# A change to a kernel

A Trainium2 kernel in raw Bass. Each change is traced through the code before it is run; then its result is given, and at the end why.

## The inputs

From the reference program:

~~~python
D_MODEL = 2048
BATCH = 1
SEQ = 512
DEPTH = 1
DEC_BATCH = 8
DEC_SEQ = 4
PAST_LEN = 4096
PAGE_SIZE = 128
S5_WIDTH = D_MODEL // 2
S5_GROUP = 16
S5_GROUPS = S5_WIDTH // S5_GROUP
S5_STATE = 64
DT_MIN = 1e-3
DT_MAX = 1e-1
POOL_WIDTH = D_MODEL // 2
POOL_WINDOWS = (2, 4, 8, 16)
POOL_GROUPS = len(POOL_WINDOWS)
POOL_GROUP_WIDTH = POOL_WIDTH // POOL_GROUPS
POOL_BUF = max(POOL_WINDOWS) - 1
IN_WIDTH = S5_WIDTH + POOL_WIDTH + 2 * D_MODEL
PEER_KEYS = 128
PEER_EXPERTS = PEER_KEYS * PEER_KEYS
PEER_HEADS = 8
PEER_QDIM = 256
PEER_HALF = PEER_QDIM // 2
PEER_TOPK = 16
PEER_BLOCK = 128
N_MOD = 6
EPS = 1e-6
kernel_name = "hybrid_s5_pool_peer_adaln_step"
~~~

The reference program's inputs, by name, type and shape:

~~~text
x_prompt: float32 [1, 512, 2048]
x_sample: float32 [8, 4, 2048]
state_s5_re: float32 [1, 8, 64, 64]
state_s5_im: float32 [1, 8, 64, 64]
state_pool: float32 [1, 8, 15, 1024]
c_prompt: float32 [1, 2048]
c_sample: float32 [8, 2048]
w_ada: float32 [1, 2048, 12288]
b_ada: float32 [1, 12288]
g_norm1: float32 [1, 2048]
g_norm2: float32 [1, 2048]
w_in: float32 [1, 2048, 6144]
s5_a_re: float32 [1, 64, 64]
s5_a_im: float32 [1, 64, 64]
s5_log_dt: float32 [1, 64]
s5_b_re: float32 [1, 64, 64, 16]
s5_b_im: float32 [1, 64, 64, 16]
s5_c_re: float32 [1, 64, 16, 64]
s5_c_im: float32 [1, 64, 16, 64]
s5_d: float32 [1, 1024]
w_glu: float32 [1, 1024, 1024]
b_glu: float32 [1, 1024]
w_pool: float32 [1, 4, 256, 256]
pool_scale: float32 [1, 1024]
w_proj_a: float32 [1, 1024, 2048]
w_proj_b: float32 [1, 1024, 2048]
w_out: float32 [1, 2048, 2048]
peer_wq: float32 [1, 2048, 2048]
peer_keys: float32 [1, 8, 2, 128, 128]
peer_u: float32 [1, 16384, 2048]
peer_v: float32 [1, 16384, 2048]
g_final: float32 [2048]
~~~

## The kernel

This version passes the check below. Parts that the changes do not touch are left out, as marked.

~~~python
import math
from contextlib import ExitStack, contextmanager
import numpy as np
import concourse.bass as bass
from concourse import mybir
F32 = mybir.dt.float32
U32 = mybir.dt.uint32
ALU = mybir.AluOpType
ACT = mybir.ActivationFunctionType
AX = mybir.AxisListType
P = 128
D = 2048
KD = D // P
T = 512
SEQS, STEPS = 8, 4
NS = SEQS * STEPS
N = T + NS
HALF = N // 2
ROWT = T // P + 1
W = D // 2
KW = W // P
G, GC, ST = 64, 16, 64
L = 64
CHUNKS = T // L
NB, NA = 4, 8
BUF = 15
WINDOWS = (2, 4, 8, 16)
MODS = 6 * KD
SH1, SC1, GT1, SH2, SC2, GT2 = (KD * i for i in range(6))
C9 = 1 + SEQS
HEADS, TOPK = 8, 16
SLOTS = HEADS * TOPK
SUMS = 4 * 16 + 12 * 4
EPS = 1e-6
LOW = -3.0e38
TWO_PI = (6.28125, 1.9350051879882812e-3, 3.019916e-7)
ROUND = 12582912.0
SLAB = 2048
RING = 0
HT = RING + 4 * SLAB
MG = HT + KD * N
UA = MG + KD * N
UB = UA + KW * N
E = UB + KW * N
BB = E + 7168
CT = BB + 2048
US = CT + 2048
PH = US + 512
MOD = PH + 4096 + C9
CON = MOD + MODS * C9
NCON = 128 + 16 + 64 + 32 + 1
BT = CON + NCON
VT = BT + MODS
CS = VT + 56
AB = CS + KD * C9
CR = AB + 64
HL = CR + 64
H0 = HL + 64
SS = H0 + 512
AT = SS + 8 + ROWT
UX = AT + 256
ID2 = UX + 8
AR = ID2 + 2 * 256
ARENA = AR + 128
X1 = UA
XN = X1 + ROWT * D
KT = PH
PICK = KT + 1160
BEST = PH + 2048
ID = [BEST + (ROWT + t) * 256 for t in range(3)] + [ID2, ID2 + 256]
S5_PAIR = 4 + 4 + KD
WQ_PAIR = S5_PAIR + 4 * (CHUNKS + 1) + 1 + 2 + 1 + 3 * KD + 2
SEMS = """consts_in c_in vec_in s5par_in h0_in c_zeroed c_weights_in b_weights_in x_in wpool_in pool_in keys_in
# ... lines 74 to 79 left out
    def __init__(self, start=0):
        self.n, self.i, self.per = start, None, 0
    def step(self, k=1):
        self.n += k
        return self.value()
    def value(self):
        return self.n if self.i is None else self.n + self.i * self.per
class Own:
    def __init__(self, eng, sem, start=0):
        self.eng, self.sem, self.count = eng, sem, Count(start)
    def did(self, instruction):
        instruction.then_inc(self.sem, 1)
        self.count.step()
    def settle(self):
        self.eng.wait_ge(self.sem, self.count.value())
    def then(self, instruction):
        self.did(instruction)
        self.settle()
@contextmanager
def loop(eng, times, *counts):
    starts = [c.n for c, _ in counts]
    with eng.Fori(0, times) as i:
        for c, per in counts:
            c.i, c.per = i, per
        yield i
    for k, ((c, per), n) in enumerate(zip(counts, starts)):
        assert c.n - n == per, (k, c.n - n, per)
        c.n, c.i = n + per * times, None
def bc(ap, axis, count):
    ap = ap.unsqueeze(axis)
    shape = list(ap.shape)
    shape[axis] = count
    return ap.to_broadcast(shape)
def at(start, n):
    return bass.ds(start, n)
def layer(nc, i_, o_):
    with ExitStack() as ctx:
        A = ctx.enter_context(nc.sbuf_tensor("arena", [P, ARENA], F32))
        ps = ctx.enter_context(nc.psum_tensor("banks", [P, 4096], F32))
        s = {n: ctx.enter_context(nc.semaphore(n)) for n in SEMS}
        ring_full = [ctx.enter_context(nc.semaphore(f"ring_full{j}")) for j in range(4)]
        u_full = [ctx.enter_context(nc.semaphore(f"u_full{j}")) for j in range(4)]
        v_full = [ctx.enter_context(nc.semaphore(f"v_full{j}")) for j in range(4)]
        def V(off, n):
            return A[:, off:off + n]
        def V3(off, a, b):
            return V(off, a * b).rearrange("p (a b) -> p a b", a=a)
        def V4(off, a, b, c):
            return V(off, a * b * c).rearrange("p (a b c) -> p a b c", a=a, b=b)
# ... lines 129 to 135 left out
        ada_rows = V(AR, 128)
        ss, rstd = V(SS, ROWT), V(SS + 8, ROWT)
        bank = [ps[:, 512 * j:512 * j + 512] for j in range(8)]
        ACC, ADA, YB = (bank[0], bank[1]), bank[2], bank[7]
        PAIR = ((bank[3], bank[4]), (bank[5], bank[6]))
        slab16 = [V3(RING + SLAB * j, 16, 128) for j in range(4)]
        slab8 = [V3(RING + SLAB * j, 8, 256) for j in range(4)]
# ... lines 143 to 146 left out
        BBT = (V3(BB, NA, 128), V3(BB + 1024, NA, 128))
        CTT = (V3(CT, NA, 128), V3(CT + 1024, NA, 128))
        ustage = V3(US, NA, L)
        W1, W2, W3, W4 = (V(PH + 512 * j, 512) for j in range(4))
        HB = [(V(PH + 2048 + 1024 * j, 512), V(PH + 2560 + 1024 * j, 512)) for j in range(2)]
        abr, abi, crr, cri, hlr, hli = (V(AB + 32 * j, 32) for j in range(6))
        h0 = (V(H0, 256), V(H0 + 256, 256))
        c_rows, vec_rows, par_rows = MG, MG + D, MG + D + 256
# ... lines 155 to 158 left out
        x1, xn = V3(X1, ROWT, D), V3(XN, ROWT, D)
# ... lines 160 to 179 left out
        def _(sp):
            def blocks(name):
                return i_[name].rearrange("(k p) n -> p k n", p=P)
# ... lines 183 to 185 left out
            def load_rows():
                sp.dma_start(x1[:, 0:4, :], i_["x_prompt"].rearrange("b (t p) d -> (b p) t d", p=P)
                             ).then_inc(s["x_in"], 16)
                for r in range(4):
                    sp.dma_start(A[32 * r:32 * r + 32, X1 + 4 * D:X1 + 5 * D],
                                 i_["x_sample"].rearrange("s t d -> (s t) d")).then_inc(s["x_in"], 16)
            def laps(times, slots, base):
                total = sum(x[4] for x in slots)
                read = [sum(x[4] for x in slots[:j + 1]) for j in range(len(slots))]
                def one(i, finished):
                    for j, (w, cols, m0, step, _) in enumerate(slots):
                        if finished[j] is not None:
                            sp.wait_ge(s["product_done"], finished[j])
                        sp.dma_start((slab16 if cols == 128 else slab8)[j],
                                     w[:, :, at((i * step + m0) * cols, cols)]).then_inc(ring_full[j], 16)
                one(0, history)
                if times > 1:
                    with sp.Fori(1, times) as i:
                        one(i, [i * total + (base - total + r) for r in read])
                for j, r in enumerate(read):
                    history[j] = base + (times - 1) * total + r
                return base + times * total
            def pairs(w, m0, mods, cols=128, products=2):
                return [(w, cols, m0, 2, products), (w_ada, 128, mods, 2, 1),
                        (w, cols, m0 + 1, 2, products), (w_ada, 128, mods + 1, 2, 1)]
            load_rows()
            b = laps(8, [(w_ada, 128, j, 4, 1) for j in range(4)], 0)
            b = laps(4, pairs(w_in, 0, GT1), b + 1)
            b = laps(4, pairs(w_in, 8, GT1 + 8), b)
            b = laps(8, pairs(w_in, 32, SH2), b)
            b = laps(1, [(w_glu, 256, j, 4, 4) for j in range(4)], b)
            sp.wait_ge(s["s5_done"], 1)
            sp.dma_start(A[0:SEQS * BUF, E:E + W], i_["state_pool"].rearrange("s r c -> (s r) c")
                         ).then_inc(s["pool_in"], 16)
            sp.dma_start(wpool, i_["w_pool"].rearrange("g (k p) n -> p (g k) n", p=P)).then_inc(s["wpool_in"], 16)
            b += 2 * KW
            b = laps(4, pairs(w_pb, 0, SC2, 256, 4), b)
            b = laps(8, [(w_in, 128, 16, 2, 2), (w_ada, 128, SC2 + 8, 1, 1),
                         (w_in, 128, 17, 2, 2), (w_pa, 256, 0, 1, 4)], b)
            b = laps(1, pairs(w_out, 0, GT2), b)
            sp.wait_ge(s["merged_ready"], 1)
            load_rows()
            b = laps(7, pairs(w_out, 2, GT2 + 2), b)
            b = laps(8, [(w_q, 128, j, 2, 2) for j in range(2)], b + 1)
            for t in range(ROWT):
                sp.wait_ge(s["fin_row"], t + 1)
                if t < 4:
                    sp.dma_start(o_["y_prompt"].rearrange("b (t p) d -> (b p) t d", p=P)[:, t, :], x1[:, t, :]
                                 ).then_inc(s["fin_out"], 16)
                else:
                    sp.dma_start(o_["y_sample"].rearrange("s t d -> (s t) d"), A[0:NS, X1 + 4 * D:X1 + 5 * D]
                                 ).then_inc(s["fin_out"], 16)
            sp.wait_ge(s["fin_out"], 16 * ROWT)
        @block.gpsimd
        def _(pool):
# ... lines 241 to 287 left out
            side = {"u": (i_["peer_u"], ubuf, uix, u_full, s["u_used"]),
                    "v": (i_["peer_v"], vbuf, vix, v_full, s["v_used"])}
            def gather(kind, r, column, early=False):
                table, buf, stage, full, freed = side[kind]
                if early:
                    buf = ubuf1
                pool.wait_ge(freed, used[kind].step())
                nc.gpsimd.tensor_copy(stage[:, r:r + 1], column).then_inc(s["idx_staged"], 1)
                pool.wait_ge(s["idx_staged"], staged.step())
                pool.sem_inc(s["pool_stood"], 1)
                nc.gpsimd.indirect_dma_start(
                    buf[r], None, table, bass.IndirectOffsetOnAxis(ap=stage[:, r:r + 1], axis=0),
                ).then_inc(full[r], 16)
            heads = Count()
            with loop(pool, HEADS - 1, (staged, TOPK), (used["u"], TOPK), (heads, 1)) as hd:
                pool.wait_ge(s["head_ready"], heads.step())
                for k in range(TOPK):
                    gather("u", k % 4, ids[0][:, at(hd * TOPK + k, 1)], early=True)
            pool.wait_ge(s["head_ready"], heads.step())
            for k in range(TOPK):
                gather("u", k % 4, ids[0][:, SLOTS - TOPK + k:SLOTS - TOPK + k + 1])
            dma(gfin, i_["g_final"].partition_broadcast(P)).then_inc(s["gfinal_in"], 16)
            for t in range(1, 4):
                with loop(pool, HEADS, (staged, 2 * TOPK), (used["u"], TOPK), (used["v"], TOPK), (heads, 1)) as hd:
                    pool.wait_ge(s["head_ready"], heads.step())
                    for k in range(TOPK):
                        gather("u", k % 4, ids[t][:, at(hd * TOPK + k, 1)])
                        gather("v", k % 4, ids[t - 1][:, at(hd * TOPK + k, 1)])
            pool.wait_ge(s["idx_ready"], 1)
            with loop(pool, 8, (staged, 20), (used["u"], 4), (used["v"], 16)) as i:
                for r in range(4):
# ... lines 319 to 325 left out
        def _(pe):
# ... lines 327 to 330 left out
            def turn(items):
                pe.wait_ge(s["pair_free"], pairs.step())
                for out, in_ in items:
                    last = nc.tensor.transpose(out, in_, ident[0:in_.shape[0], 0:in_.shape[0]])
                last.then_inc(s["pair_full"], 1)
            def pair():
                return PAIR[pairs.n % 2]
            def arrived(j):
                pe.wait_ge(ring_full[j], lap.value() * 16 + 16)
            def product(weights, src, blocks, halves=(0, 1)):
                for h in halves:
                    pe.wait_ge(s["acc_free"], acc.step())
                    for n, (w, k) in enumerate(zip(weights, blocks)):
                        last = mm(ACC[h][:, 0:HALF], w, src[:, k, HALF * h:HALF * h + HALF],
                                  start=n == 0, stop=n == len(blocks) - 1)
                    last.then_inc(s["product_done"], 1)
            def main16(j, src, halves=(0, 1)):
                if 0 in halves:
                    arrived(j)
                product([slab16[j][:, k, :] for k in range(16)], src, range(16), halves)
            def main8(j, src):
                arrived(j)
                for m in range(2):
                    product([slab8[j][:, k, 128 * m:128 * m + 128] for k in range(8)], src, range(8))
            def ada_turn():
                pe.wait_ge(s["ada_free"], ada_.step())
                return mm(ADA[:, 128:128 + C9], ada_rows, fold[:, 0:C9], start=True, stop=True)
            def ada(j):
                arrived(j)
                ada_turn()
                for k in range(KD):
                    q = k % 4
                    last = mm(ADA[32 * q:32 * q + C9, 0:128], cT[:, k, :], slab16[j][:, k, :],
                              start=k < 4, stop=k >= KD - 4)
                last.then_inc(s["product_done"], 1)
            pe.wait_ge(s["consts_in"], 16)
            pe.wait_ge(s["silu_done"], 1)
            X, Z = pair()
            turn([(X[:, C9 * k:C9 * k + C9], A[0:C9, c_rows + 128 * k:c_rows + 128 * k + 128]) for k in range(KD)])
            pe.wait_ge(s["vec_in"], 96)
            X, Z = pair()
            turn([(X[:, 0:MODS], A[0:MODS, vec_rows:vec_rows + 128]),
                  (Z[:, 0:56], A[0:56, vec_rows + 128:vec_rows + 256])])
            pe.wait_ge(s["rows_laid"], 1)
            X, Z = pair()
            turn([(X[:, 32 * k:32 * k + 32], A[0:32, par_rows + 128 * k:par_rows + 128 * k + 128])
                  for k in range(3)])
            pe.wait_ge(s["h0_in"], 64)
            X, Z = pair()
            turn([((X, Z)[k][:, 128 * u:128 * u + 128], h0_rows[k][:, u, :]) for k in range(2) for u in range(2)])
            pe.wait_ge(s["col_ready"], 1)
            mm(ADA[:, 0:128], ada_rows, ada_rows, start=True, stop=True)
            with loop(pe, 8, (lap, 1), (ada_, 4)):
                for j in range(4):
                    ada(j)
                lap.step()
            ada_turn().then_inc(s["product_done"], 1)
            pe.wait_ge(s["c_weights_in"], 16 * 16)
            for k in range(2):
                X, Z = pair()
                turn([((X, Z)[a // 4][:, 128 * (a % 4):128 * (a % 4) + 128], c_wide[k][:, a, :]) for a in range(NA)])
            pe.wait_ge(s["bb_ready"], 1)
            for k in range(2):
                X, Z = pair()
                turn([((X, Z)[a // 4][:, 128 * (a % 4):128 * (a % 4) + 128],
                       b_wide[k][:, 4 * a:4 * a + 4, :].rearrange("p a b -> p (a b)")) for a in range(NA)])
            def rows_to_columns(src):
                for k in range(KD):
                    X, Z = pair()
                    turn([(X[:, 128 * t:128 * t + 128] if t < 4 else Z[:, 0:128],
                           src[:, t, 128 * k:128 * k + 128]) for t in range(ROWT)])
            def columns_to_rows(src, wide):
                for k in range(KD):
                    X, Z = pair()
                    turn([(X[:, 128 * t:128 * t + 128], src[:, k, 128 * t:128 * t + 128]) for t in range(4)]
                         + [(Z[:, 0:128], wide[:, k, :])])
# ... lines 407 to 415 left out
            def s5_in(b, n):
                X, Z = pair()
                pe.wait_ge(s["pair_free"], pairs.step())
                for k, out in enumerate((X, Z)):
                    for a in range(NA):
                        last = mm(out[:, n * a:n * a + n], BBT[k][32 * b:32 * b + 32, a, :],
                                  ustage[32 * b:32 * b + 32, a, 0:n], start=True, stop=True)
                last.then_inc(s["pair_full"], 1)
            def s5_out(b, n):
                pe.wait_ge(s["h_ready"], h_in.step())
                if b == 0:
                    pe.wait_ge(s["y_free"], yfree.step())
                hr, hi = HB[b % 2]
                for a in range(NA):
                    out = YB[32 * b:32 * b + 32, n * a:n * a + n]
                    mm(out, CTT[0][:, a, 32 * b:32 * b + 32], hr[:, n * a:n * a + n], start=True, stop=False)
                    last = mm(out, CTT[1][:, a, 32 * b:32 * b + 32], hi[:, n * a:n * a + n], start=False, stop=True)
                last.then_inc(s["y_done"], 1)
            stages = Count()
            def chunk(after):
                for b in range(NB):
                    if b < NB - 1:
                        s5_in(b + 1, L)
                    else:
                        pe.wait_ge(s["staged"], stages.step())
                        s5_in(0, after)
                    main16(2 * (b // 2), hT, (b % 2,))
                    if b % 2:
                        ada(2 * (b // 2) + 1)
                    s5_out(b, L)
                lap.step()
# ... lines 447 to 456 left out
            X, Z = pair()
# ... lines 458 to 460 left out
            for c0, n in ((T - BUF, BUF), (T, NS)):
                X, Z = pair()
# ... lines 463 to 469 left out
            X, Z = pair()
# ... lines 471 to 488 left out
                main16(2, hT)
                main8(3, yaT)
                lap.step()
            pe.wait_ge(s["merged_ready"], 1)
            with loop(pe, 8, (lap, 1), (acc, 4), (ada_, 2)):
                for j in (0, 2):
                    main16(j, mT)
                    ada(j + 1)
                lap.step()
            ada_turn().then_inc(s["product_done"], 1)
            pe.wait_ge(s["expand_ready"], 1)
            columns_to_rows(hT, V3(MG, KD, 128))
            pe.wait_ge(s["xn_ready"], 2)
# ... lines 502 to 505 left out
            for half in range(2):
                X, Z = pair()
                turn([((X, Z)[k // 4][:, 128 * (k % 4):128 * (k % 4) + 128], keys_nat[:, 8 * half + k, :])
                      for k in range(8)])
            pe.wait_ge(s["keys_laid"], 1)
            with loop(pe, 8, (lap, 1), (acc, 4), (pairs, 2)) as i:
                for j in range(2):
                    main16(j, mT)
                    X, Z = pair()
                    pe.wait_ge(s["pair_free"], pairs.step())
                    pe.wait_ge(s["acc_free"], acc.value() + 2)
                    for t in range(ROWT):
                        last = mm(X[:, 128 * t:128 * t + 128] if t < 4 else Z[:, 0:128],
                                  qT[j][:, 128 * t:128 * t + 128],
                                  V(KT, 2048)[:, at((i * 2 + j) * 128, 128)], start=True, stop=True)
                    last.then_inc(s["pair_full"], 1)
                lap.step()
            pe.wait_ge(s["expand_ready"], 3)
            for q, rows in ((0, 128), (1, 128), (0, NS), (1, NS)):
                X, Z = pair()
                off = HT + (0 if rows == 128 else 2048)
                turn([((X, Z)[k // 4][0:rows, 128 * (k % 4):128 * (k % 4) + 128],
                       V(off + rows * (8 * q + k), rows)) for k in range(8)])
            pe.wait_ge(s["pair_full"], pairs.value())
            pe.sem_inc(s["v_used"], 4)
            vlap, dg = Count(), Count()
            for t in range(ROWT):
                rows = 128 if t < 4 else NS
                acc4 = psum4[t % 2]
                pe.wait_ge(s["peer_free"], t + 1)
                def slots(first, last_):
                    for r in range(4):
                        pe.wait_ge(s["diag_ready"], dg.step())
                        pe.wait_ge(v_full[r], vlap.value() * 16 + 16)
                        for n in range(4):
                            last = mm(acc4[0:rows, 512 * n:512 * n + 512], diag[r][:, 0:rows],
                                      vbuf[r][:, 512 * n:512 * n + 512],
                                      start=first and r == 0, stop=last_ and r == 3)
                        last.then_inc(s["v_used"], 1)
                    vlap.step()
# ... lines 546 to 550 left out
        def _(act):
# ... lines 552 to 556 left out
            act.sem_inc(s["ada_free"], 1)
            def read(h, out, func, free=True, **kw):
                act.wait_ge(s["product_done"], product.step())
                fn(out, ACC[h][:, 0:HALF], func, **kw).then_inc(s["acc_free"], 1)
                acc.step()
            def ada(m, rows=True):
                act.wait_ge(s["product_done"], product.step())
                if rows:
                    fn(ada_rows, ADA[:, 0:128], ACT.Copy)
                fn(A[:, at(m * C9 + (MOD - C9), C9)], ADA[:, 128:128 + C9], ACT.Identity,
                   bias=A[:, at(m + (BT - 1), 1)]).then_inc(s["ada_free"], 1)
                adas.step()
            def block_of(base, m):
                return [A[:, at(base + m * N + HALF * h, HALF)] for h in range(2)]
            def done(name, k=1):
                act.wait_ge(s["acc_free"], acc.value())
                act.sem_inc(s[name], k)
            def row_norms(src, junk):
                for t in range(ROWT):
                    own.then(fn(junk, src[:, t, :], ACT.Square, accum_out=ss[:, t:t + 1]))
                act.sem_inc(s["act_to_dve"], 1)
                act.wait_ge(s["dve_to_act"], from_dve.step())
                fn(rstd, rstd, ACT.Sqrt).then_inc(s["act_to_dve"], 1)
            act.wait_ge(s["c_in"], 32)
            cr = A[0:C9, c_rows:c_rows + D]
            fn(cr, cr, ACT.Silu).then_inc(s["silu_done"], 1)
            dt, lr, ph, phabs = (V(PH + 64 + 32 * j, 32) for j in range(4))
            act.wait_ge(s["dve_to_act"], from_dve.step())
            fn(dt, dt, ACT.Exp).then_inc(s["act_to_dve"], 1)
            act.wait_ge(s["dve_to_act"], from_dve.step())
            fn(lr, lr, ACT.Exp)
            fn(ph, ph, ACT.Sin)
            act.wait_ge(s["consts_in"], 16)
            fn(phabs, phabs, ACT.Sin, scale=-1.0, bias=half_pi).then_inc(s["act_to_dve"], 1)
            act.wait_ge(s["x_in"], 80)
            row_norms(x1, V(HT, D))
            act.wait_ge(s["mods_ready"], 1)
            with loop(act, 8, (product, 4), (adas, 4)) as i:
                for j in range(4):
                    ada(i * 4 + j)
            ada(GT1, rows=False)
            act.wait_ge(s["ada_free"], adas.value())
            act.sem_inc(s["mods_ready"], 1)
            for base, m0, name in ((UA, 0, "ua_ready"), (UB, 8, "ub_ready")):
# ... lines 601 to 606 left out
                if name == "ua_ready":
                    fn(ustage, uaT[:, :, 0:L], ACT.Copy).then_inc(s["staged"], 1)
            pairs.n = S5_PAIR
            def chunk(c, last):
                for b in range(NB):
                    read(b % 2, block_of(MG, c * 2 + b // 2)[b % 2], ACT.Sigmoid)
                    if b % 2:
                        ada(c * 2 + (SH2 + b // 2))
                    if b == 2:
                        act.wait_ge(s["pair_full"], pairs.step(4))
                        if last:
                            fn(ustage[:, :, 0:NS], uaT[:, :, T:N], ACT.Copy).then_inc(s["staged"], 1)
                        else:
                            src = V(UA, KW * N).rearrange("p (a n) -> p a n", a=KW)
                            fn(ustage, src[:, :, at(c * L + L, L)], ACT.Copy).then_inc(s["staged"], 1)
# ... lines 622 to 634 left out
            def piece_out(h):
                act.wait_ge(s["piece_done"], pieces.step())
                read(h, piece[h], ACT.Copy)
# ... lines 638 to 643 left out
            with loop(act, 8, (product, 9), (acc, 8), (adas, 1), (pieces, 4)) as i:
                act.wait_ge(s["piece_done"], pieces.value() + 2)
                for j in range(2):
                    for h in range(2):
# ... lines 648 to 650 left out
                for _ in range(2):
                    for h in range(2):
                        piece_out(h)
            act.wait_ge(s["ada_free"], adas.value())
            with loop(act, 8, (product, 6), (acc, 4), (adas, 2)) as i:
                for j in range(2):
                    m = i * 2 + j
                    gate = A[:, at(m * C9 + (MOD + GT1 * C9), 1)]
                    read(0, A[:, at(m * N + HT, HALF)], ACT.Copy, scale=gate)
                    act.wait_ge(s["product_done"], product.step())
                    fn(A[:, at(m * N + (HT + HALF), T - HALF)], ACC[1][:, 0:T - HALF], ACT.Copy, scale=gate)
                    fn(A[:, at(m * N + (HT + T), NS)], ACC[1][:, T - HALF:HALF], ACT.Copy
                       ).then_inc(s["acc_free"], 1)
                    acc.step()
                    ada(m + GT2)
            ada(MODS, rows=False)
            act.wait_ge(s["ada_free"], adas.value())
            done("out_ready")
            act.wait_ge(s["x1_ready"], 1)
            row_norms(x1, V(MG + D, D))
            pairs.n = WQ_PAIR - 1
            with loop(act, 4, (product, 8), (acc, 8), (pairs, 4)):
                for j in range(4):
                    act.wait_ge(s["pair_full"], pairs.value())
                    pairs.step()
                    read(0, qT[j % 2][:, 0:HALF], ACT.Copy)
                    act.wait_ge(s["product_done"], product.step())
                    fn(qT[j % 2][:, HALF:T], ACC[1][:, 0:T - HALF], ACT.Copy)
                    fn(qT[j % 2][:, T:640].rearrange("p (r n) -> p r n", r=4),
                       bc(ACC[1][:, T - HALF:HALF], 1, 4), ACT.Copy).then_inc(s["acc_free"], 1)
                    acc.step()
            vused = Count()
            for st in range(ROWT + 1):
                if st:
                    t, n = st - 1, (32 if st - 1 < 4 else 8)
# ... lines 686 to 692 left out
                if st < ROWT:
                    cols = 128 if st < 4 else 32
                    act.wait_ge(s["act_ready"], st + 1)
                    fn(expo[:, 0:cols], expo[:, 0:cols], ACT.Exp).then_inc(s["gelu_ready"], 1)
                    fn(wts[st % 2][:, 0:cols], acts[st % 2][:, 0:cols], ACT.Gelu).then_inc(s["gelu_ready"], 1)
                if st:
                    act.wait_ge(s["fin_in"], st)
                    fn(V(KT + 1153, 1), V(KT + 1152, 1), ACT.Sqrt).then_inc(s["fin_sum"], 1)
        @block.vector
        def _(dve):
# ... lines 703 to 713 left out
            def take():
                X, Z = PAIR[full.n % 2]
                dve.wait_ge(s["pair_full"], full.step())
                return X, Z
            def signal(name):
                settle()
                pf.settle()
                dve.sem_inc(s[name], 1)
            def to_act():
                signal("dve_to_act")
            def act_back():
                dve.wait_ge(s["act_to_dve"], from_act.step())
            did(v.memset(ada_rows, 0.0))
            for k in range(2):
                did(v.memset(V(MG + 3328 + 1024 * k, 1024), 0.0))
                did(v.memset(V(MG + 6400 + 1024 * k, 1024), 0.0))
            signal("c_zeroed")
            dve.wait_ge(s["s5par_in"], 48)
            did(cp(A[0:32, par_rows + 256:par_rows + 384].rearrange("p (g q) -> p g q", g=2),
                   bc(A[0:32, par_rows + 384:par_rows + 386], 2, ST)))
            signal("rows_laid")
            X, _ = take()
            pf.did(cp(V(CS, KD * C9), X[:, 0:KD * C9]))
            signal("col_ready")
            X, Z = take()
            did(cp(V(BT, MODS), X[:, 0:MODS]))
            pf.did(cp(vecs, Z[:, 0:56]))
            signal("mods_ready")
            X, _ = take()
            are, aim, dt, lr, ph, phabs, q, t1, t2, t3, t4, fre, fim, den = (V(PH + 32 * j, 32) for j in range(14))
            for k, dst in enumerate((are, aim, dt)):
                last = cp(dst.rearrange("p (b a) -> p b a", b=NB),
                          X[:, 32 * k:32 * k + 32].rearrange("p (a b) -> p b a", b=NB))
                (did if k < 2 else pf.did)(last)
            X, Z = take()
# ... lines 749 to 804 left out
                               ALU.subtract if k == 0 else ALU.add))
                settle()
            signal("bb_ready")
            def row_norms(src, dst):
                act_back()
                then(ts(ss, ss, 1.0 / D, EPS, ALU.mult, ALU.add))
                did(v.reciprocal(rstd, ss))
                to_act()
                act_back()
                for t in range(ROWT):
                    did(ts(dst[:, t, :], src[:, t, :], rstd[:, t:t + 1], None, ALU.mult))
                signal("xn_ready")
            row_norms(x1, x1)
            for k in range(2):
                X, Z = take()
                did(ts(V(CT + 1024 * k, 512), X, (1.0, -1.0)[k], None, ALU.mult))
                pf.did(ts(V(CT + 1024 * k + 512, 512), Z, (1.0, -1.0)[k], None, ALU.mult))
            for k in range(2):
                X, Z = take()
                did(cp(V(BB + 1024 * k, 512), X))
                pf.did(cp(V(BB + 1024 * k + 512, 512), Z))
            def modulate(base, dst, gain, sc, sh):
                g = mod[:, sc:sc + KD, :]
                then(v.scalar_tensor_tensor(out=g, in0=g, scalar=1.0, in1=bc(gain, 2, C9),
                                            op0=ALU.add, op1=ALU.mult))
                with loop(dve, 8, (full, 2), (pf.count, 2), (me.count, 2)) as i:
                    for j in range(2):
                        k = i * 2 + j
                        X, Z = take()
                        did(ts(A[:, at(k * N + base, T)], X, A[:, at(k * C9 + (MOD + sc * C9), 1)],
                               A[:, at(k * C9 + (MOD + sh * C9), 1)], ALU.mult, ALU.add))
                        pf.did(cp(A[:, at(k * N + (base + T), NS)], Z[:, 0:NS]))
                settle()
                pf.settle()
                seq = dst[:, :, T:N].rearrange("p k (q t) -> p k q t", q=SEQS)
                then(tt(seq, seq, bc(mod[:, sc:sc + KD, 1:C9], 3, STEPS), ALU.mult))
                then(tt(seq, seq, bc(mod[:, sh:sh + KD, 1:C9], 3, STEPS), ALU.add))
# ... lines 842 to 881 left out
            def carry(hr, hi, cr, ci, w, br, bi):
                did(tt(w[0], br, hr, ALU.mult))
                did(tt(w[1], bi, hi, ALU.mult))
                did(tt(w[2], br, hi, ALU.mult))
                did(tt(w[3], bi, hr, ALU.mult))
                settle()
                did(tt(cr, w[0], w[1], ALU.subtract))
                did(tt(ci, w[2], w[3], ALU.add))
                settle()
            def unit(b, sz, view, cos, sin, cf, cr, ci, first, save):
                X, Z = take()
# ... lines 893 to 924 left out
            def outputs(chunk_columns, n):
                did(tt(W1[:, 0:NA * n].rearrange("p (a n) -> p a n", a=NA), chunk_columns, bc(dT, 2, n), ALU.mult))
                settle()
                dve.wait_ge(s["y_done"], ylast.step(4))
                tt(chunk_columns, W1[:, 0:NA * n].rearrange("p (a n) -> p a n", a=NA),
                   YB[:, 0:NA * n].rearrange("p (a n) -> p a n", a=NA), ALU.add).then_inc(s["y_free"], 1)
                dve.wait_ge(s["y_free"], yout.step())
            ylast, yout = Count(2), Count(1)
            def chunk(before):
                carry(hlr, hli, crr, cri, [V(PH + 32 * j, 32) for j in range(4)], abr, abi)
                for b in range(NB):
                    col = slice(8 * b, 8 * b + 8)
                    unit(b, 512, lambda w: w, tabc[:, b].rearrange("p a t -> p (a t)"),
                         tabs[:, b].rearrange("p a t -> p (a t)"), coef[:, b].rearrange("p a t -> p (a t)"),
                         crr[:, col], cri[:, col],
                         lambda w: w.rearrange("p (a t) -> p a t", a=NA)[:, :, 0],
                         (hlr[:, col], hli[:, col],
                          lambda w: w.rearrange("p (a t) -> p a t", a=NA)[:, :, L - 1]))
                    if b == 0 and before is not None:
                        outputs(before, L)
# ... lines 945 to 950 left out
            def by_state(w):
                return w.rearrange("p (i q) -> p i q", q=SEQS)
# ... lines 953 to 977 left out
            X, Z = take()
            did(cp(A[0:32, PH:PH + 256], X[0:32, 0:256]))
            pf.did(cp(V(PH + 256, 512), Z))
            for rows, dst in ((BUF, out_prompt_rows), (NS, out_sample_rows)):
                X, Z = take()
# ... lines 983 to 986 left out
            PA, PB = V3(PH, 2, T + BUF), V3(PH + 1054, 2, T + BUF)
# ... lines 988 to 1003 left out
            EX = V(PH + 2108, 1216).rearrange("p (a q e) -> p a q e", a=KW, q=SEQS)
            EB = [V(PH + 3324 + 304 * j, 304).rearrange("p (a q e) -> p a q e", a=2, q=SEQS) for j in range(2)]
            X, Z = take()
# ... lines 1007 to 1027 left out
            def gated(m, h, gate=None):
                dst = A[:, at(m * N + (MG + HALF * h), HALF)]
                if gate is None:
                    dve.wait_ge(s["acc_free"], acc.step())
                    tt(dst, dst, piece[h], ALU.mult).then_inc(s["piece_done"], 1)
                else:
                    then(tt(piece[h], piece[h], gate, ALU.mult))
                    tt(dst, dst, piece[h], ALU.add).then_inc(s["piece_done"], 1)
# ... lines 1036 to 1053 left out
            def rows_from_pairs(dst, op):
                with loop(dve, 8, (full, 2), (pf.count, 2), (me.count, 2)) as i:
                    for j in range(2):
                        X, Z = take()
                        x4 = dst[:, 0:4, at((i * 2 + j) * 128, 128)]
                        xs = dst[:, 4, at((i * 2 + j) * 128, 128)]
                        X4 = X.rearrange("p (t n) -> p t n", t=4)
                        if op:
                            did(tt(x4, x4, X4, ALU.add))
                            pf.did(tt(xs, xs, Z[:, 0:128], ALU.add))
                        else:
                            did(cp(x4, X4))
                            pf.did(cp(xs, Z[:, 0:128]))
            rows_from_pairs(x1, True)
            signal("x1_ready")
            row_norms(x1, xn)
            modulate(MG, mT, g2T, SC2, SH2)
            did(cp(V(HT, D).rearrange("p (k r n) -> p k r n", k=KD, r=4), bc(mT[:, :, T:N], 2, 4)))
            signal("expand_ready")
            rows_from_pairs(xn, False)
            for half in range(2):
                X, Z = take()
# ... lines 1076 to 1082 left out
            filled = [Count() for _ in range(4)]
            def dot(r, t, column, early=False):
                row = (ubuf1 if early else ubuf)[r]
                dve.wait_ge(u_full[r], filled[r].step(16))
                v.scalar_tensor_tensor(out=row, in0=row, scalar=1.0, in1=xn[:, t, :],
                                       op0=ALU.mult, op1=ALU.mult, accum_out=acts[t % 2][:, column]
                                       ).then_inc(s["u_used"], 1)
            def top16(src, spare, score, index, dots):
                def stand():
                    settle()
                    dve.sem_inc(s["dve_stood"], 1)
# ... lines 1094 to 1111 left out
                def __init__(self, tile, head, early=False):
                    self.tile, self.head, self.early, self.k = tile, head, early, 0
                def __call__(self, k=1):
                    for _ in range(min(k, TOPK - self.k)):
                        dot(self.k % 4, self.tile, at(self.head * TOPK + self.k, 1), self.early)
                        self.k += 1
# ... lines 1118 to 1152 left out
            def choose_later(tile, hd, dots):
                cur = [V(PICK + 672 + 32 * j, 32) for j in range(2)]
                did(cp(cur[0], V(BEST + 256 * tile, 256)[:, at(hd * 32, 32)]))
                did(cp(cur[1], V(ID[tile], 256)[:, at(hd * 32, 32)]))
                settle()
                choose(tile, hd, *(c.rearrange("p (h k) -> p h k", h=2) for c in cur), PICK, dots)
            def head(hd, dots):
                for half in range(2):
                    X, Z = take()
                    src = [X[:, 128 * t:128 * t + 128] for t in range(4)] + [Z[:, 0:128]]
                    top16(src, [S2[:, t, :] for t in range(ROWT)], [tsc[:, t, half, :] for t in range(ROWT)],
                          [tix[:, t, half, :] for t in range(ROWT)], dots)
                    dve.sem_inc(s["pair_free"], 1)
                    pf.count.step()
                did(cp(V3(BEST + 256, 4, 256)[:, :, at(hd * 32, 32)], tsc[:, 1:5].rearrange("p t h k -> p t (h k)")))
                for first, n in ((1, 2), (3, 2)):
                    did(cp(V3(ID[first], n, 256)[:, :, at(hd * 32, 32)],
                           tix[:, first:first + n].rearrange("p t h k -> p t (h k)")))
                tif = V3(HT + 2240, 2, 16)
                then(cp(tif, tix[:, 0]))
                choose(0, hd, tsc[:, 0], tif, HT + 2304, dots)
                dots(TOPK)
                dve.sem_inc(s["head_ready"], 1)
            head(0, lambda k=1: None)
            with loop(dve, HEADS - 1, (full, 2), (pf.count, 2), (me.count, 79),
                      *((c, 64) for c in filled)) as hd:
                head(hd + 1, Dots(0, hd, early=True))
            did(cp(V(HT, D).rearrange("p (k n) -> p k n", k=KD), bc(mod[:, GT2:GT2 + KD, 0], 2, 128)))
            for q in range(SEQS):
                did(cp(V3(HT + D, KD, NS)[:, :, STEPS * q:STEPS * q + STEPS],
                       bc(mod[:, GT2:GT2 + KD, 1 + q], 2, STEPS)))
# ... lines 1184 to 1186 left out
            for dst, rows in ((gt2P, 128), (gt2S, NS)):
                for q in range(2):
                    X, Z = take()
# ... lines 1190 to 1259 left out
INPUTS = {
# ... lines 1261 to 1268 left out
OUTPUTS = {
# ... lines 1270 to 1273 left out
RETURNED = [(1, T, D), (SEQS, STEPS, D), (1, 1, G, ST), (1, 1, G, ST), (1, 1, BUF, W), (1, SEQS, G, ST),
            (1, SEQS, G, ST), (1, SEQS, BUF, W)]
def constants():
    c = np.zeros((P, NCON), np.float32)
    c[:, 0:128] = np.eye(P)
    c[:, 128:144] = np.arange(16)
    for g, w in enumerate(WINDOWS):
        c[:, 144 + 16 * g:160 + 16 * g] = w / np.minimum(np.arange(16) + 1, w)
    c[:, 208:240] = np.tile(np.eye(NS), (4, 1))
    c[:, 240] = math.pi / 2
    return c
def kernel(**inputs):
# ... lines 1286 to 1293 left out
    for name, a in arrays.items():
        ins[name] = nc.dram_tensor(name, a.shape, F32, kind="ExternalInput").ap()
    for name, shape in OUTPUTS.items():
        outs[name] = nc.dram_tensor(name, shape, F32, kind="ExternalOutput").ap()
# ... lines 1298 to 1301 left out
~~~

## The check

Each version is built for the chip and then run in the instruction-level simulator with its race detector on. The run must end, and the outputs must be finite and agree with the reference within bounds. A version can fail by a data race, a semaphore race, a deadlock, NaN or inf, wrong values, a read of memory that it has not written, or a refusal by the build. The simulator fills memory that was never written with NaN and refuses most reads of bytes that still belong to an earlier tile.

## Change 1, to the kernel above

~~~diff
--- before.py
+++ after.py
@@ -189,27 +189,32 @@
                 for r in range(4):
                     sp.dma_start(A[32 * r:32 * r + 32, X1 + 4 * D:X1 + 5 * D],
                                  i_["x_sample"].rearrange("s t d -> (s t) d")).then_inc(s["x_in"], 16)
-            def laps(times, slots, base):
-                total = sum(x[4] for x in slots)
-                read = [sum(x[4] for x in slots[:j + 1]) for j in range(len(slots))]
-                def one(i, finished):
+            def laps(times, slots, base, ring=4):
+                n, total = len(slots), sum(x[4] for x in slots)
+                read = [sum(x[4] for x in slots[:j + 1]) for j in range(n)]
+                def one(i, first):
                     for j, (w, cols, m0, step, _) in enumerate(slots):
-                        if finished[j] is not None:
-                            sp.wait_ge(s["product_done"], finished[j])
-                        sp.dma_start((slab16 if cols == 128 else slab8)[j],
-                                     w[:, :, at((i * step + m0) * cols, cols)]).then_inc(ring_full[j], 16)
-                one(0, history)
+                        if j >= ring:
+                            finished = i * total + (base + read[j - ring])
+                        else:
+                            finished = history[j] if first else i * total + (base - total + read[j + n - ring])
+                        if finished is not None:
+                            sp.wait_ge(s["product_done"], finished)
+                        sp.dma_start((slab16 if cols == 128 else slab8)[j % ring],
+                                     w[:, :, at((i * step + m0) * cols, cols)]).then_inc(ring_full[j % ring], 16)
+                one(0, True)
                 if times > 1:
                     with sp.Fori(1, times) as i:
-                        one(i, [i * total + (base - total + r) for r in read])
-                for j, r in enumerate(read):
-                    history[j] = base + (times - 1) * total + r
+                        one(i, False)
+                for j in range(ring):
+                    history[j] = base + (times - 1) * total + read[n - ring + j]
                 return base + times * total
             def pairs(w, m0, mods, cols=128, products=2):
                 return [(w, cols, m0, 2, products), (w_ada, 128, mods, 2, 1),
                         (w, cols, m0 + 1, 2, products), (w_ada, 128, mods + 1, 2, 1)]
+            b = laps(1, [(w_ada, 128, j, 4, 1) for j in range(4)], 0)
             load_rows()
-            b = laps(8, [(w_ada, 128, j, 4, 1) for j in range(4)], 0)
+            b = laps(7, [(w_ada, 128, 4 + j, 4, 1) for j in range(4)], b)
             b = laps(4, pairs(w_in, 0, GT1), b + 1)
             b = laps(4, pairs(w_in, 8, GT1 + 8), b)
             b = laps(8, pairs(w_in, 32, SH2), b)
@@ -222,11 +227,12 @@
             b = laps(4, pairs(w_pb, 0, SC2, 256, 4), b)
             b = laps(8, [(w_in, 128, 16, 2, 2), (w_ada, 128, SC2 + 8, 1, 1),
                          (w_in, 128, 17, 2, 2), (w_pa, 256, 0, 1, 4)], b)
-            b = laps(1, pairs(w_out, 0, GT2), b)
+            b = laps(1, [(w_out, 128, j, 4, 2) for j in range(4)], b + 1)
             sp.wait_ge(s["merged_ready"], 1)
             load_rows()
-            b = laps(7, pairs(w_out, 2, GT2 + 2), b)
-            b = laps(8, [(w_q, 128, j, 2, 2) for j in range(2)], b + 1)
+            b = laps(3, [(w_out, 128, 4 + j, 4, 2) for j in range(4)], b)
+            laps(8, [(w_q, 128, 0, 2, 2), (w_q, 128, 1, 2, 2), (w_ada, 128, GT2, 2, 1), (w_ada, 128, GT2 + 1, 2, 1)],
+                 b, ring=2)
             for t in range(ROWT):
                 sp.wait_ge(s["fin_row"], t + 1)
                 if t < 4:
@@ -303,6 +309,7 @@
                 pool.wait_ge(s["head_ready"], heads.step())
                 for k in range(TOPK):
                     gather("u", k % 4, ids[0][:, at(hd * TOPK + k, 1)], early=True)
+            pool.wait_ge(s["mods_ready"], 3)
             pool.wait_ge(s["head_ready"], heads.step())
             for k in range(TOPK):
                 gather("u", k % 4, ids[0][:, SLOTS - TOPK + k:SLOTS - TOPK + k + 1])
@@ -371,6 +378,12 @@
             X, Z = pair()
             turn([(X[:, 0:MODS], A[0:MODS, vec_rows:vec_rows + 128]),
                   (Z[:, 0:56], A[0:56, vec_rows + 128:vec_rows + 256])])
+            pe.wait_ge(s["col_ready"], 1)
+            mm(ADA[:, 0:128], ada_rows, ada_rows, start=True, stop=True)
+            with loop(pe, 2, (lap, 1), (ada_, 4)):
+                for j in range(4):
+                    ada(j)
+                lap.step()
             pe.wait_ge(s["rows_laid"], 1)
             X, Z = pair()
             turn([(X[:, 32 * k:32 * k + 32], A[0:32, par_rows + 128 * k:par_rows + 128 * k + 128])
@@ -378,9 +391,7 @@
             pe.wait_ge(s["h0_in"], 64)
             X, Z = pair()
             turn([((X, Z)[k][:, 128 * u:128 * u + 128], h0_rows[k][:, u, :]) for k in range(2) for u in range(2)])
-            pe.wait_ge(s["col_ready"], 1)
-            mm(ADA[:, 0:128], ada_rows, ada_rows, start=True, stop=True)
-            with loop(pe, 8, (lap, 1), (ada_, 4)):
+            with loop(pe, 6, (lap, 1), (ada_, 4)):
                 for j in range(4):
                     ada(j)
                 lap.step()
@@ -489,13 +500,12 @@
                 main16(2, hT)
                 main8(3, yaT)
                 lap.step()
+            ada_turn().then_inc(s["product_done"], 1)
             pe.wait_ge(s["merged_ready"], 1)
-            with loop(pe, 8, (lap, 1), (acc, 4), (ada_, 2)):
-                for j in (0, 2):
+            with loop(pe, 4, (lap, 1), (acc, 8)):
+                for j in range(4):
                     main16(j, mT)
-                    ada(j + 1)
                 lap.step()
-            ada_turn().then_inc(s["product_done"], 1)
             pe.wait_ge(s["expand_ready"], 1)
             columns_to_rows(hT, V3(MG, KD, 128))
             pe.wait_ge(s["xn_ready"], 2)
@@ -508,7 +518,7 @@
                 turn([((X, Z)[k // 4][:, 128 * (k % 4):128 * (k % 4) + 128], keys_nat[:, 8 * half + k, :])
                       for k in range(8)])
             pe.wait_ge(s["keys_laid"], 1)
-            with loop(pe, 8, (lap, 1), (acc, 4), (pairs, 2)) as i:
+            with loop(pe, 8, (lap, 2), (acc, 4), (pairs, 2), (ada_, 2)) as i:
                 for j in range(2):
                     main16(j, mT)
                     X, Z = pair()
@@ -520,6 +530,10 @@
                                   V(KT, 2048)[:, at((i * 2 + j) * 128, 128)], start=True, stop=True)
                     last.then_inc(s["pair_full"], 1)
                 lap.step()
+                for j in range(2):
+                    ada(j)
+                lap.step()
+            ada_turn().then_inc(s["product_done"], 1)
             pe.wait_ge(s["expand_ready"], 3)
             for q, rows in ((0, 128), (1, 128), (0, NS), (1, NS)):
                 X, Z = pair()
@@ -580,6 +594,10 @@
             act.wait_ge(s["c_in"], 32)
             cr = A[0:C9, c_rows:c_rows + D]
             fn(cr, cr, ACT.Silu).then_inc(s["silu_done"], 1)
+            act.wait_ge(s["mods_ready"], 1)
+            with loop(act, 2, (product, 4), (adas, 4)) as i:
+                for j in range(4):
+                    ada(i * 4 + j)
             dt, lr, ph, phabs = (V(PH + 64 + 32 * j, 32) for j in range(4))
             act.wait_ge(s["dve_to_act"], from_dve.step())
             fn(dt, dt, ACT.Exp).then_inc(s["act_to_dve"], 1)
@@ -588,12 +606,14 @@
             fn(ph, ph, ACT.Sin)
             act.wait_ge(s["consts_in"], 16)
             fn(phabs, phabs, ACT.Sin, scale=-1.0, bias=half_pi).then_inc(s["act_to_dve"], 1)
-            act.wait_ge(s["x_in"], 80)
-            row_norms(x1, V(HT, D))
-            act.wait_ge(s["mods_ready"], 1)
-            with loop(act, 8, (product, 4), (adas, 4)) as i:
+            with loop(act, 4, (product, 4), (adas, 4)) as i:
                 for j in range(4):
-                    ada(i * 4 + j)
+                    ada(i * 4 + (8 + j))
+            act.wait_ge(s["dve_to_act"], from_dve.step())
+            fn(rstd, rstd, ACT.Sqrt).then_inc(s["act_to_dve"], 1)
+            with loop(act, 2, (product, 4), (adas, 4)) as i:
+                for j in range(4):
+                    ada(i * 4 + (24 + j))
             ada(GT1, rows=False)
             act.wait_ge(s["ada_free"], adas.value())
             act.sem_inc(s["mods_ready"], 1)
@@ -651,8 +671,9 @@
                 for _ in range(2):
                     for h in range(2):
                         piece_out(h)
+            ada(GT2, rows=False)
             act.wait_ge(s["ada_free"], adas.value())
-            with loop(act, 8, (product, 6), (acc, 4), (adas, 2)) as i:
+            with loop(act, 8, (product, 4), (acc, 4)) as i:
                 for j in range(2):
                     m = i * 2 + j
                     gate = A[:, at(m * C9 + (MOD + GT1 * C9), 1)]
@@ -662,15 +683,12 @@
                     fn(A[:, at(m * N + (HT + T), NS)], ACC[1][:, T - HALF:HALF], ACT.Copy
                        ).then_inc(s["acc_free"], 1)
                     acc.step()
-                    ada(m + GT2)
-            ada(MODS, rows=False)
-            act.wait_ge(s["ada_free"], adas.value())
             done("out_ready")
             act.wait_ge(s["x1_ready"], 1)
             row_norms(x1, V(MG + D, D))
             pairs.n = WQ_PAIR - 1
-            with loop(act, 4, (product, 8), (acc, 8), (pairs, 4)):
-                for j in range(4):
+            with loop(act, 8, (product, 6), (acc, 4), (pairs, 2), (adas, 2)) as i:
+                for j in range(2):
                     act.wait_ge(s["pair_full"], pairs.value())
                     pairs.step()
                     read(0, qT[j % 2][:, 0:HALF], ACT.Copy)
@@ -679,6 +697,11 @@
                     fn(qT[j % 2][:, T:640].rearrange("p (r n) -> p r n", r=4),
                        bc(ACC[1][:, T - HALF:HALF], 1, 4), ACT.Copy).then_inc(s["acc_free"], 1)
                     acc.step()
+                for j in range(2):
+                    ada(i * 2 + (GT2 + j))
+            ada(MODS, rows=False)
+            act.wait_ge(s["ada_free"], adas.value())
+            act.sem_inc(s["mods_ready"], 1)
             vused = Count()
             for st in range(ROWT + 1):
                 if st:
@@ -728,10 +751,6 @@
                 did(v.memset(V(MG + 3328 + 1024 * k, 1024), 0.0))
                 did(v.memset(V(MG + 6400 + 1024 * k, 1024), 0.0))
             signal("c_zeroed")
-            dve.wait_ge(s["s5par_in"], 48)
-            did(cp(A[0:32, par_rows + 256:par_rows + 384].rearrange("p (g q) -> p g q", g=2),
-                   bc(A[0:32, par_rows + 384:par_rows + 386], 2, ST)))
-            signal("rows_laid")
             X, _ = take()
             pf.did(cp(V(CS, KD * C9), X[:, 0:KD * C9]))
             signal("col_ready")
@@ -739,6 +758,10 @@
             did(cp(V(BT, MODS), X[:, 0:MODS]))
             pf.did(cp(vecs, Z[:, 0:56]))
             signal("mods_ready")
+            dve.wait_ge(s["s5par_in"], 48)
+            did(cp(A[0:32, par_rows + 256:par_rows + 384].rearrange("p (g q) -> p g q", g=2),
+                   bc(A[0:32, par_rows + 384:par_rows + 386], 2, ST)))
+            signal("rows_laid")
             X, _ = take()
             are, aim, dt, lr, ph, phabs, q, t1, t2, t3, t4, fre, fim, den = (V(PH + 32 * j, 32) for j in range(14))
             for k, dst in enumerate((are, aim, dt)):
@@ -805,8 +828,7 @@
                                ALU.subtract if k == 0 else ALU.add))
                 settle()
             signal("bb_ready")
-            def row_norms(src, dst):
-                act_back()
+            def normalise(src, dst):
                 then(ts(ss, ss, 1.0 / D, EPS, ALU.mult, ALU.add))
                 did(v.reciprocal(rstd, ss))
                 to_act()
@@ -814,7 +836,11 @@
                 for t in range(ROWT):
                     did(ts(dst[:, t, :], src[:, t, :], rstd[:, t:t + 1], None, ALU.mult))
                 signal("xn_ready")
-            row_norms(x1, x1)
+            dve.wait_ge(s["x_in"], 80)
+            for t in range(ROWT):
+                then(v.scalar_tensor_tensor(out=V(HT, D), in0=x1[:, t, :], scalar=1.0, in1=x1[:, t, :],
+                                            op0=ALU.mult, op1=ALU.mult, accum_out=ss[:, t:t + 1]))
+            normalise(x1, x1)
             for k in range(2):
                 X, Z = take()
                 did(ts(V(CT + 1024 * k, 512), X, (1.0, -1.0)[k], None, ALU.mult))
@@ -1066,7 +1092,8 @@
                             pf.did(cp(xs, Z[:, 0:128]))
             rows_from_pairs(x1, True)
             signal("x1_ready")
-            row_norms(x1, xn)
+            act_back()
+            normalise(x1, xn)
             modulate(MG, mT, g2T, SC2, SH2)
             did(cp(V(HT, D).rearrange("p (k r n) -> p k r n", k=KD, r=4), bc(mT[:, :, T:N], 2, 4)))
             signal("expand_ready")
@@ -1177,6 +1204,7 @@
             with loop(dve, HEADS - 1, (full, 2), (pf.count, 2), (me.count, 79),
                       *((c, 64) for c in filled)) as hd:
                 head(hd + 1, Dots(0, hd, early=True))
+            dve.wait_ge(s["mods_ready"], 3)
             did(cp(V(HT, D).rearrange("p (k n) -> p k n", k=KD), bc(mod[:, GT2:GT2 + KD, 0], 2, 128)))
             for q in range(SEQS):
                 did(cp(V3(HT + D, KD, NS)[:, :, STEPS * q:STEPS * q + STEPS],
~~~

### Trace

1. Inventory of the diff.
   - `laps` gains `ring`. It touches the RING slabs, `ring_full[0..3]`, `product_done` waits and `history`.
   - The first ada laps split 1+7 around `load_rows` (`x_in`).
   - w_out becomes 1+3 laps of four slabs. w_q laps carry w_ada GT2 slabs with `ring=2`.
   - pool waits `mods_ready` 3 before gathering into `ubuf`.
   - PE: `col_ready` and the zeroing matmul move up, with 2 ada laps before `rows_laid` and 6 after. The extra `ada_turn` precedes w_out, w_out loses ada, and w_q gains two ada and a final turn (bank 2).
   - ACT: ada 0-7, 8-23 and 24-31 are interleaved, and the first `row_norms` shrinks to its Sqrt. GT2 work moves to the w_q loop, with a third `mods_ready`.
   - DVE: `rows_laid` moves after `mods_ready`. DVE computes the first squares into `V(HT, D)` and `ss`, `normalise` replaces `row_norms`, and there is a `mods_ready` 3 wait before GT2 is read.

2. SP formulas, ring 4. The first lap has base 0 and read [1,2,3,4], history [None]*4 presumably (its definition is not printed), then history becomes [1,2,3,4]. The second call has base 4. Trip 0 waits 1,2,3,4. Trip 1, slot 0 waits 4+(4-4+1)=5, and trip 6 waits 24+1=25. PE's slot-0 ada of lap n ends at 4n+1, so lap 7 needs lap 6's 25: equal. Weights are blocks `4 + j` + 4i, 4..31. b=32 and the unchanged `b + 1` covers the extra turn.

3. w_out. Are the bases shifted? PE now issues `ada_turn().then_inc(s["product_done"], 1)` before `merged_ready`, and SP uses `b + 1`. With total 8 and read [2,4,6,8], call two (base b+9) trip 0 waits history b+1+2 for slot 0. PE's lap 0 slot 0 ends there. Blocks j, then 4+j+4i, cover 0..15. PE has `(lap, 1), (acc, 8)`: 4 slots times 2 halves. ACT reads 8 trips × 4 = 32 products, and PE makes 4×8 = 32. The order is block 0 h0, h1, block 1..., which matches m = i*2+j.

4. w_q with ring 2. read=[2,4,5,6], total 6, base B.
   - Trip 0: slots 0 and 1 wait history from w_out, the third load waits B+2, the fourth B+4.
   - Trip 1: slot 0 waits 6+(B-6+5)=B+5, slot 1 B+6, then B+8, B+10. Trip 7: B+41, B+42, B+44, B+46.
   - PE per trip: main16(0) ends at +2, main16(1) at +4, ada(0) at +5, ada(1) at +6. Each reload follows the last reader of its slab.
   - `arrived` uses lap: per trip `lap.step()` twice and `(lap, 2)`, so slab 0 expects one more 16 for each. SP increments `ring_full[0]` twice per trip. Two DMAs on one semaphore are never both in flight, since the second waits for a product made after PE saw the first.
   - B carries no +1 because the extra turn is already counted in step 3.

5. ACT in w_q. Per j: `read(0, ...)` one and the explicit step one, 4 in total, then two `ada`, so product 6, acc 4, pairs 2, adas 2. All equal the declared values, and PE increments in that same order. The PE wait `acc.value() + 2` ignores ada. Can it lock? PE's pair matmul needs ACT's read of that j. ACT for j=1 needs j=0's pair, already issued before main16(1). ada(0) needs SP at B+2, passed. No cycle.

6. Mod indices. `ada(m)` writes block m-1. ACT covers m=0..7, then 8+4i+j = 8..23, then 24..31, and `ada(GT1, rows=False)` writes 31. For GT2=80, `ada(GT2, rows=False)` writes 79, the w_q loop has m=80..95, and `ada(MODS, rows=False)` writes 95. m=80 writes block 79 a second time, raw, after DVE turned it into (1+sc)*gain. Is it still needed, or racing? `modulate(MG, mT, g2T, SC2, SH2)` ends before `signal("expand_ready")`. PE waits `expand_ready` 2 ahead of its second `columns_to_rows` and w_q, and ACT's write needs PE's product. Printed later readers take only GT2 blocks. Closed by the `expand_ready` 2 wait.

7. Does DVE see SC2 complete, now that the ada waits before `out_ready` are gone? ACT does `ada(GT2, rows=False)` and `act.wait_ge(s["ada_free"], adas.value())` before the w_out loop, so block 79 has landed before `done("out_ready")` and before `row_norms` signals DVE.

8. Early ada. ada(0) reads bias column BT-1, which is the constants' column 240. ACT's own `consts_in` wait is now later. But ACT waits `mods_ready` 1, which DVE raises after taking pairs that PE transposed after `pe.wait_ge(s["consts_in"], 16)`. The order is transitive. It writes MOD-C9 = PH+4096, below block 0. `ada_rows` zeros and cT come before `col_ready`, which PE still waits on before the zeroing matmul.

9. Start-up cycle? PE: two pair turns, 8 ada, par turn, h0 turn, 24 ada, turn, then c_weights. ACT: Silu, `mods_ready` 1, 8 ada, two DVE exchanges, 16 ada, Sqrt, 8 ada. DVE reaches `mods_ready` from the first two turns alone. It then lays rows, needs the par and h0 turns, which follow 8 ada that ACT is free to drain, and exchanges with ACT. While DVE waits for Sqrt, ACT needs products 9..24, which PE issues without DVE. No cycle. SP waits only on products.

10. Handshake counts. act_to_dve: Exp 1, Sin 2, Sqrt 3. DVE: two returns in the parameter part (partly left out), then one in `normalise`. In the second use ACT sends statistics and Sqrt, and DVE calls `act_back()` then `normalise`. dve_to_act stays at three, then one.

11. DVE squares. `dve.wait_ge(s["x_in"], 80)` replaces ACT's wait. The second load comes only after `merged_ready`. Each `then` settles, so the junk in HT and `ss` are ordered before `ts(ss, ...)`. The form is that of `dot`. ACT previously wrote the same HT range with no wait on PE's weight transposes, so weights living there would already have been exposed. DVE's later hT writes are in its own settled order.

12. Moved `rows_laid`: it writes par_rows+256..383, below the zeroed MG+3328, and the `s5par_in` wait moves with it. PE's par turn still waits `rows_laid`.

13. New overlap in time: ACT writes MOD blocks while DVE runs its parameter work. Printed scratch is PH+0..447, below MOD. Lines 749 to 804 are left out and not guessed at.

14. Late lifetime. cT, `ada_rows`, BT and bank 2 now live through w_q. XN ends at UA+20480 = PH, ID[0..2] end at PH+4096, and ID2 ends at AR, so none touches MOD, CS or AR. ring=2 leaves slabs 2 and 3 as free as before. Other peer buffers are declared in left-out lines. Bank 2's next user, `psum4`, comes after `pe.wait_ge(s["expand_ready"], 3)`, and the printed order puts the gt2 expansion after DVE's `mods_ready` 3.

15. Pool. Early gathers use `ubuf1`, and `ubuf[0]` and `ubuf[1]` are first touched after `mods_ready` 3. ACT raises that after its last ada, hence after PE's last slab read. ACT's last ada does not need any gather behind that wait, and head 7 needs only early gathers and pairs issued before the last ada. No lock. The 1, 2, 3 values are one DVE increment, then two ACT ones in order.

16. Weighing. No printed line gives a fault. The riskiest new access is the w_ada slab loaded over slab 0 in w_q, closed by `finished = i * total + (base + read[j - ring])`, B+2 on trip 0. The remaining doubt is a left-out buffer sharing CS, BT or MOD. The forecast is a pass.

Verdict before the run: it passes the check (chance of passing: 84 in 100).

### Result

The version passed the check.

## Why change 1 passed

A near version failed with a data race:

~~~text
RaceCondition: Single-core race (core 0)
WRITE(arena) without proper synchronization with prior op READ(arena) which is PE instruction #6490, but this WRITE is only synchronized with PE instructions through #6488. The current op is SDMA packets on SWDGE queue 0 (qPoolDynamic) engines 0,1,2,3,4,5,6,7,8,9,10,11,12,13,14,15 (#163 on engine 0).
Prior Instruction I-5584 :  PE Matmult out=[dt.float32@banks_set+1024:[[4096, 9], [1, 128]]] in=[dt.float32@arena_set:[[53207, 128], [1, 128]], dt.float32@arena_set+51442:[[53207, 128], [1, 9]]] start_tensor_calc=True stop_tensor_calc=False tile_size=(128, 32) tile_position=(0, 0) 
[cut]
~~~

From that version to this one:

~~~diff
--- before.py
+++ after.py
@@ -310,4 +310,5 @@
                 for k in range(TOPK):
                     gather("u", k % 4, ids[0][:, at(hd * TOPK + k, 1)], early=True)
+            pool.wait_ge(s["mods_ready"], 3)
             pool.wait_ge(s["head_ready"], heads.step())
             for k in range(TOPK):
~~~

The easiest place to break is the hand-over of slab 0 from the moved `w_ada` work to the late peer gathers. PE now runs `ada(j)` after the two pair products of each w_q trip. `head_ready` 8 follows only the last trip's pairs, so it says nothing about that trip's `ada(0)`.

`pool.wait_ge(s["mods_ready"], 3)` covers it. ACT raises the third count after `ada(MODS, rows=False)` and its `ada_free` wait, so after PE's last slab read.

The near version differs only by lacking that line. Its message names a `qPoolDynamic` write to the arena against a PE read at arena offset 0, which is `RING`, with 128 columns. The second operand, 51442, recounts to `CS`, and the output at 1024 is bank 2 from partition 0: the k=0 matmul of `ada(0)`. The write is synchronized only through #6488, and the read is #6490. The writer is likely a first late gather into `ubuf[0]`; its address is left out, but the overlap is in the message. The last trip is likewise inferred.

The rule, an overwrite must be ordered after every earlier read, comes from the message. The slab reloads are held by the `product_done` waits in `laps`, which recount correctly.

On a chip. No chip run of this version is shown, and a pass in the simulator leaves that open.

The trace in hindsight. The forecast was right. Step 15 decided it: it traced `mods_ready` 3 to ACT's last ada and PE's last slab read, and the near run bears it out.

Step 5 is false at "ACT for j=1 needs j=0's pair". `WQ_PAIR` is 114, so on the first trip j=0 waits `pair_full` 113 and j=1 waits 114, already reached before w_q. The pair of j=0 brings 115 and is first needed by the next trip's j=0. The absence of a cycle stands.

Step 16 ranked the slab reload highest; the near run shows the late gather was the exposed access. Steps 2, 10, 11, 13 and 14 rested partly on left-out lines. The pass settles, for the simulator, the doubt about buffers sharing `CS`, `BT` or `MOD`.

To carry over. When weight work moves into a later loop, check every later reuse of its slabs: a wait on an earlier product of the same trip, here `head_ready`, does not cover reads that PE issues after that product.
